# A change to a kernel

A Trainium2 kernel in Tile for eight cores. Each change is traced through the code before it is run; then its result is given, and at the end why.

## The inputs

From the reference program:

~~~python
D_MODEL = 1024
BATCH = 1
SEQ = 512
DEPTH = 2
CTX_LEN = 256
GRID_W = 64
N_EVEN = (DEPTH + 1) // 2
N_ODD = DEPTH // 2
EPS = 1e-6
M_HEADS = 4
M_HEAD_DIM = D_MODEL // M_HEADS
M_WIDTH = M_HEADS * M_HEAD_DIM
M_CHUNK = 128
M_CONV = 3
P_WINDOWS = (2, 4, 8, 16)
P_GROUPS = len(P_WINDOWS)
P_GROUP_DIM = D_MODEL // P_GROUPS
P_WIDTH = P_GROUPS * P_GROUP_DIM
AB_WIDTH = M_WIDTH + P_WIDTH
N_GATE = 4 * M_HEADS
GATE_OFF = 5 * M_WIDTH + 2 * P_WIDTH
AB_IN = GATE_OFF + N_GATE
A_HEADS = 16
A_KV_HEADS = 4
A_GROUP = A_HEADS // A_KV_HEADS
A_HEAD_DIM = D_MODEL // A_HEADS
A_WIDTH = A_HEADS * A_HEAD_DIM
A_KV_WIDTH = A_KV_HEADS * A_HEAD_DIM
A_WINDOW = 128
A_BLOCK = 128
A_BAND = A_BLOCK + 2 * A_WINDOW
ROPE_BASE = 10000.0
C_IN = 2 * A_WIDTH + 2 * A_KV_WIDTH
kernel_name = 'hybrid_mlstm_pool_swa_diffusion_trunk'
f32 = jnp.float32
_drawn_inputs = setup_float32
def setup_float32(seed: int = 0) -> dict:
    key = jax.random.key(0)
    ks = jax.random.split(key, 20)
    nrm = lambda k, shape, s: jax.random.normal(k, shape, f32) * s
    kg = jax.random.split(ks[9], 2)
    i_bias = nrm(kg[0], (N_EVEN, 2, M_HEADS), 0.1)
    f_bias = jnp.linspace(3.0, 6.0, M_HEADS, dtype=f32) + nrm(kg[1], (N_EVEN, 2, M_HEADS), 0.1)
    return {
        'x': nrm(ks[0], (BATCH, SEQ, D_MODEL), 1.0),
        'c': nrm(ks[1], (BATCH, D_MODEL), 1.0),
        'ctx': nrm(ks[2], (BATCH, CTX_LEN, D_MODEL), 1.0),
        'c_ctx': nrm(ks[3], (D_MODEL,), 1.0),
        'w_mod': nrm(ks[4], (DEPTH, D_MODEL, 3 * D_MODEL), 0.5 * D_MODEL ** -0.5),
        'b_mod': nrm(ks[5], (DEPTH, 3 * D_MODEL), 0.01),
        'g_pre': 1.0 + nrm(ks[6], (DEPTH, D_MODEL), 0.02),
        'g_post': 1.0 + nrm(ks[7], (DEPTH, D_MODEL), 0.02),
        'ab_w_in': nrm(ks[8], (N_EVEN, D_MODEL, AB_IN), D_MODEL ** -0.5),
        'ab_b_gate': jnp.stack([i_bias, f_bias], axis=2).reshape(N_EVEN, N_GATE),
        'ab_conv': nrm(ks[10], (N_EVEN, M_CONV, 2 * M_WIDTH), M_CONV ** -0.5),
        'ab_mnorm': 1.0 + nrm(ks[11], (N_EVEN, M_WIDTH), 0.02),
        'ab_pool_w': nrm(ks[12], (N_EVEN, P_GROUPS, P_GROUP_DIM, P_GROUP_DIM), P_GROUP_DIM ** -0.5),
        'ab_pool_scale': 1.0 + nrm(ks[13], (N_EVEN, P_WIDTH), 0.02),
        'ab_w_out': nrm(ks[14], (N_EVEN, AB_WIDTH, D_MODEL), AB_WIDTH ** -0.5),
        'c_w_in': nrm(ks[15], (N_ODD, D_MODEL, C_IN), D_MODEL ** -0.5),
        'c_sink': nrm(ks[16], (N_ODD, A_HEADS), 1.0),
        'c_w_out': nrm(ks[17], (N_ODD, A_WIDTH, D_MODEL), A_WIDTH ** -0.5),
    }
def setup_float32(seed=0):
    import zlib
    import numpy as np
    out = dict(_drawn_inputs(seed))
    spreads = {}
    factors = {'g_pre': 3.705, 'g_post': 7.055, 'ab_mnorm': 22.064, 'ab_pool_scale': 8.0, 'c_sink': 64.0}
    for name, (base, spread) in spreads.items():
        noise = np.random.default_rng([zlib.crc32(name.encode()), seed]).standard_normal(out[name].shape)
        drawn = base * np.exp(spread * noise) if base else spread * noise
        out[name] = __import__('jax').numpy.asarray(drawn.astype(out[name].dtype))
    for name, factor in factors.items():
        out[name] = (out[name] * factor).astype(out[name].dtype)
    return out
def setup_inputs():
    return {k: jnp.asarray(v).astype(jnp.bfloat16) for k, v in setup_float32(0).items()}
~~~

## The kernel

This version passes the check below. Parts that the changes do not touch are left out, as marked.

~~~python
from contextlib import ExitStack
import numpy as np
import ml_dtypes
import concourse.bass as bass
from concourse import mybir
from concourse.replica_groups import (
    PhysicalAddress,
    get_dma_mask_from_physical,
    logical_to_physical_core_id,
)
BF = mybir.dt.bfloat16
HF = mybir.dt.float16
F32 = mybir.dt.float32
AF = mybir.ActivationFunctionType
OP = mybir.AluOpType
ET = mybir.EngineType
AX = mybir.AxisListType
G8 = [list(range(8))]
BIG = 1.0e30
EPS = 1e-6
bf16 = ml_dtypes.bfloat16
def input_shard_spec():
    return {"w_mod": (None, None, ("core_a", "core_b", "hbm"))}
def _local_x(hf):
    return (lambda u: 255 - u) if hf == 0 else (lambda u: 256 + u)
def _local_c(hf):
    return (lambda u: 127 - u) if hf == 0 else (lambda u: 128 + u)
def _qa(r):
    return ((r + 4) % 8) * 32
def _qb(r):
    return 256 + 32 * r
def _tables():
# ... lines 33 to 36 left out
    for r in range(8):
# ... lines 38 to 52 left out
        def band(n, loc, nl):
            g = np.zeros((n, nl))
            for u in range(nl):
                t = loc(u)
                lo, hi = max(0, t - half), min(n, t + half)
                g[lo:hi, u] += 1.0 / (hi - lo)
                g[t, u] -= 1.0
            return g
        lx, lc = _local_x(hf), _local_c(hf)
        gx, gc = band(512, lx, 256), band(256, lc, 128)
        G = tg[r]
        for j in range(2):
            for i in range(128):
                G[i, j * 256:(j + 1) * 256] = gx[lx(j * 128 + i)]
        for i in range(128):
            G[i, 512:640] = gc[lc(i)]
        for i in range(8):
            G[i, 640:768] = gc[lc(i - 8)]
            G[8 + i, 768:1024] = gx[lx(i - 8)]
        for blk in range(2):
            for q in range(32):
                tq = (_qa(r), _qb(r))[blk] + q
# ... lines 75 to 87 left out
        for blk in range(2):
            for q in range(32):
# ... lines 90 to 92 left out
                for d in range(64):
                    sg = -s[d // 2] if d % 2 == 0 else s[d // 2]
                    for two in range(2):
                        tf[r, two * 64 + d, blk * 32 + q] = c[d // 2]
# ... lines 97 to 112 left out
    sb = np.concatenate([ident, swap], 1).astype(np.float16)
# ... lines 114 to 127 left out
def _peer(arm, r):
    pa = arm.pa
    log = arm.logical - arm.logical % 8 + r
    phys = logical_to_physical_core_id(log % 128, pa.node_id)
    q = PhysicalAddress.from_phys(phys, node_id=pa.node_id)
    mask = get_dma_mask_from_physical(pa.phys, q.phys)
    return dict(pid=q.pnc, routing_id=q.rid, dma_engine_mask=mask)
def _engines(arm, r):
    log = arm.logical - arm.logical % 8 + r
    phys = logical_to_physical_core_id(log % 128, arm.pa.node_id)
    q = PhysicalAddress.from_phys(phys, node_id=arm.pa.node_id)
    return bin(get_dma_mask_from_physical(q.phys, arm.pa.phys)).count("1")
def kernel(tc, ins, outs):
    nc = tc.nc
    V, A, T, S, Pl = nc.vector, nc.scalar, nc.tensor, nc.sync, nc.gpsimd
    SYNC = mybir.DependencyInfo(mybir.DependencyClass.Sync, mybir.DependencyReason.DATA)
    def after(inst, other):
        tc.add_manual_dep(inst.ins, other.ins.name, SYNC, reason="throttle")
    tan, tgn, tmn, tfn = _tables()
    sbn, sfn = _static()
    TA = nc.inline_tensor(tan, name="tab_core_a")
    TG = nc.inline_tensor(tgn, name="tab_core_g")
    TM = nc.inline_tensor(tmn, name="tab_core_m")
    TF = nc.inline_tensor(tfn, name="tab_core_f")
    SBt = nc.inline_tensor(sbn, name="tab_stat_h")
    SFt = nc.inline_tensor(sfn, name="tab_stat_f")
    NLE, EXPS = "natural_log_exp_and_others", "exp_and_others"
    with (
        tc.sbuf_pool(name="sb", bufs=1) as sb,
        tc.sbuf_pool(name="wk", bufs=2) as wk,
        tc.tile_pool(name="dr", bufs=1, space=bass.MemoryType.DRAM) as dr,
        tc.manual_schedule(engines={ET.SP, ET.Activation, ET.PE, ET.DVE, ET.Pool}),
        ExitStack() as phase,
    ):
# ... lines 162 to 164 left out
        def pst():
            return ps.tile([128, 512], F32, name="ps1", tag="ps1")
        def psh():
            return ps.tile([128, 1024], HF, name="ps1b", tag="ps1")
        def psb():
            return ps3.tile([128, 512], F32, name="pb", tag="pb")
        wz = sb.tile([128, 512], BF, name="wz")
        V.memset(wz[:], 0.0)
        def warm(n):
            pw = pst()
            for _ in range(n):
                T.matmul(pw[:], lhsT=wz[:, 0:128], rhs=wz[:], start=True, stop=True)
        WM = ins["w_mod"].rearrange("l (k p) c -> l p k c", p=128)
        wmods = [sb.tile([128, 8, 384], BF, name="wmod0", tag="wmod")]
        vrc = sb.tile([16, 128], BF, name="vrc")
        vrm = sb.tile([80, 128], BF, name="vrm")
        vrv = sb.tile([48, 128], BF, name="vrv")
        sbt = sb.tile([128, 256], HF, name="sbt")
        S.dma_start(out=vrc[0:8, :], in_=ins["c"][0].rearrange("(k p) -> k p", p=128))
        A.dma_start(out=vrc[8:16, :], in_=ins["c_ctx"].rearrange("(k p) -> k p", p=128))
        S.dma_start(out=sbt[:, 0:256], in_=SBt[:, 0:256])
        S.dma_start(out=wmods[0][:], in_=WM[0])
        A.preload_act_table_set(NLE)
        A.dma_start(out=vrm[0:48, :], in_=ins["b_mod"].rearrange("l (k p) -> (l k) p", p=128))
        A.dma_start(out=vrm[48:64, :], in_=ins["g_pre"].rearrange("l (k p) -> (l k) p", p=128))
# ... lines 190 to 192 left out
        def core_rows(tab):
            return tab[bass.ds(pid, 1)].rearrange("a p f -> (a p) f")
        x16 = sb.tile([128, 8, 1024], BF, name="x16", tag="x16")
        xt = x16[:, 0:4, :]
        xn = x16[:, 4:8, :].bitcast(HF)
        X, C = ins["x"][0], ins["ctx"][0]
        S.dma_start(out=xt[:, 1, :], in_=X[bass.ds(128 + 128 * hf, 128), :])
        S.dma_start(out=xt[:, 2, :], in_=X[bass.ds(384 * hf, 128), :])
        S.dma_start(out=xt[0:8, 3, :], in_=C[bass.ds(128 - 8 * hf, 8), :])
        S.dma_start(out=xt[8:16, 3, :], in_=X[bass.ds(256 - 8 * hf, 8), :])
        tb = sb.tile([128, 160], HF, name="tb")
        S.dma_start(out=tb[:], in_=core_rows(TA))
        S.dma_start(out=xt[:, 0, :], in_=C[bass.ds(128 * hf, 128), :])
        A.dma_start(out=vrv[:], in_=ins["ab_conv"][0].rearrange("t (c p) -> (t c) p", p=128))
        brow = sb.tile([1, 16], BF, name="brow")
        A.dma_start(out=brow[:], in_=ins["ab_b_gate"][:, :])
        tf = sb.tile([128, 192], F32, name="tf")
        Wi = ins["ab_w_in"][0].rearrange("(k p) c -> p k c", p=128)
        wv = sb.tile([128, 8, 272], BF, name="wv", tag="wv")
        wkk = sb.tile([128, 8, 256], BF, name="wkk", tag="wkk")
        wq = sb.tile([128, 8, 256], BF, name="wq", tag="wq")
        w16 = sb.tile([128, 8, 1024], BF, name="w16", tag="w16")
        woz, wug, wpg = w16[:, :, 0:512], w16[:, :, 512:768], w16[:, :, 768:1024]
        g_wv = S.dma_start(out=wv[:, :, 0:256], in_=Wi[:, :, bass.ds(2048 + h * 256, 256)])
        S.dma_start(out=wv[:, :, 256:272], in_=Wi[:, :, 7168:7184])
        S.dma_start(out=tf[:], in_=core_rows(TF))
        sinkr = sb.tile([4, 4], BF, name="sinkr")
        S.dma_start(out=vrm[64:80, :], in_=ins["g_post"].rearrange("l (k p) -> (l k) p", p=128))
        S.dma_start(out=sinkr[:], in_=ins["c_sink"][0].rearrange("(g i) -> g i", i=4))
        sf = sb.tile([128, 1024], F32, name="sf")
        sfb = sb.tile([128, 1024], BF, name="sfb", tag="PX")
        S.dma_start(out=sfb[:], in_=SFt[:])
        S.dma_start(out=wkk[:], in_=Wi[:, :, bass.ds(1024 + h * 256, 256)])
        S.dma_start(out=wq[:], in_=Wi[:, :, bass.ds(h * 256, 256)])
        identf, Jf, LE, GE = (sf[:, i * 128:(i + 1) * 128] for i in range(4))
        Gm = sb.tile([128, 1024], HF, name="Gm")
        poolw = sb.tile([128, 2, 256], BF, name="poolw")
        rowv = sb.tile([1, 512], BF, name="rowv")
        woA = sb.tile([128, 8, 1024], BF, name="woA", tag="woA")
        woB = sb.tile([128, 8, 1024], BF, name="woB", tag="woB")
        WO = ins["ab_w_out"][0].rearrange("(k p) c -> p k c", p=128)
        CW = ins["c_w_in"][0].rearrange("(k p) c -> p k c", p=128)
        CO = ins["c_w_out"][0].rearrange("(gp two i d) c -> two d gp i c", gp=2, two=2, i=4)
        cwkv = sb.tile([128, 8, 512], BF, name="cwkv")
        tm = sb.tile([128, 768], BF, name="tm")
        qz = sb.tile([128, 2, 2, 2, 4, 32], HF, name="qz")
# ... lines 239 to 243 left out
        ones_f = sb.tile([128, 128], F32, name="ones_f")
        V.memset(ones_f[:], 1.0)
        ones_b = sb.tile([128, 128], BF, name="ones_b")
        V.memset(ones_b[:], 1.0)
        epsc = sb.tile([128, 1], F32, name="epsc")
        V.memset(epsc[:], EPS)
        def rsqrt(out, ss, n, p):
            A.activation(out, ss, AF.Ln, scale=1.0 / n, bias=epsc[0:p, :])
            A.activation(out, out, AF.Exp, scale=-0.5)
        zero32 = sb.tile([32, 128], F32, name="zero32")
        V.memset(zero32[:], 0.0)
        keep = sb.tile([128, 32], F32, name="keep")
        V.memset(keep[:], 1.0)
        V.memset(keep[:, 16:17], 0.0)
        SL = sb.tile([128, 2, 2, 32], F32, name="SL")
        Pl.memset(SL[:], 0.0)
        gmask = sb.tile([128, 2, 32], F32, name="gmask")
# ... lines 261 to 264 left out
        inc_ = sb.tile([128, 33], F32, name="inc_")
        Pl.memset(inc_[:, 0:1], 0.0)
        exr = sb.tile([1, 33], F32, name="exr")
        Pl.memset(exr[:, 0:1], 0.0)
        mhalf = sb.tile([128, 4], F32, name="mhalf")
        V.memset(mhalf[:], -0.5)
        def pow_rsqrt(out, ms_):
            n = ms_.shape[-1]
            Pl.tensor_tensor(out, ms_, mhalf[:, 0:n], OP.pow)
# ... lines 274 to 276 left out
        e16 = sb.tile([128, 16], F32, name="e16")
# ... lines 278 to 280 left out
        cs = sb.tile([128, 8, 2], HF, name="cs")
        V.tensor_tensor(cs[:].rearrange("p k j -> p j k"), pcs_[:, 0:16].rearrange("p (j k) -> p j k", j=2),
                        e16[:].rearrange("p (j k) -> p j k", j=2), OP.mult)
        trig = []
        def mod_mm(l):
            pm = pst()
            for ct in range(3):
                for k in range(8):
                    T.matmul(pm[:, ct * 2:ct * 2 + 2], lhsT=wmods[l][:, k, ct * 128:(ct + 1) * 128],
                             rhs=cs[:, k, :], start=k == 0, stop=k == 7)
            return pm
        def mod_send(l):
            pm = mod_mm(l)
            mine = sb.tile([128, 6], F32, name=f"mine{l}")
            V.tensor_copy(mine[:], pm[:, 0:6])
            ev = sb.tile([128, 8, 6], F32, name=f"ev{l}")
            with tc.collective(replica_groups=G8, shared_outs=[ev[:]], sems=1) as cc:
                (rs,) = cc.sems
                inc = cc.remote_dma_broadcast_einops(ev[:], mine[:], remote_sem=rs, repeat="R p f -> S p R f")
                trig.append(cc.last_trigger)
                cc.wait_inc(rs, inc, acquire=[ev[:]])
            return ev
        def mod_finish(l, ev, eng=V):
            md = sb.tile([128, 24, 2], F32, name=f"md{l}")
# ... lines 305 to 308 left out
            gs = sb.tile([128, 2, 8], F32, name=f"gs{l}")
# ... lines 310 to 320 left out
        mkb = sb.tile([128, 2, 128], BF, name="mkb")
# ... lines 322 to 324 left out
        vc = sb.tile([128, 64], F32, name="vc")
# ... lines 326 to 329 left out
        hxT = sb.tile([128, 8, 416], HF, name="hxT")
        V.memset(hxT[:, :, 136:144], 0.0)
        V.memset(hxT[:, :, 408:416], 0.0)
        ss = sb.tile([128, 4], F32, name="ss")
        rs0 = sb.tile([128, 4], F32, name="rs0")
        junk = sb.tile([128, 1024], BF, name="junk")
        junk2 = sb.tile([128, 1024], BF, name="junk2", tag="PY")
        pT = [ps2.tile([128, 4, 512], HF, name="psT", tag="psd") for _ in range(2)]
        OFF = {0: 8, 1: 152, 2: 280}
        def sumsq(t, p, eng):
            if eng == 0:
                A.activation(junk[0:p, :], xt[0:p, t, :], AF.Square, accum_out=ss[0:p, t:t + 1])
            else:
                V.scalar_tensor_tensor(junk2[0:p, :], xt[0:p, t, :], 1.0, xt[0:p, t, :], OP.mult, OP.mult,
                                       accum_out=ss[0:p, t:t + 1])
        def dst_c(k):
            return pTc[k // 4][:, (k % 4) * 136:(k % 4 + 1) * 136]
        def turn_x(t, p):
            V.tensor_scalar(xn[0:p, t, :], xt[0:p, t, :], rs0[0:p, t:t + 1], None, OP.mult)
            for k in range(8):
                dx = pT[k // 4][:, k % 4, :]
                src = xn[0:p, t, k * 128:(k + 1) * 128]
                if t == 0:
                    T.transpose(dst_c(k)[:, 8:136], src, perm)
                elif t < 3:
                    T.transpose(dx[:, OFF[t]:OFF[t] + 128], src, perm)
                else:
                    T.transpose(dx[:, 136:152], src, permh)
                    T.transpose(dst_c(k)[:, 0:16], src, permh)
        def rs_x(t, p):
            rsqrt(rs0[0:p, t:t + 1], ss[0:p, t:t + 1], 1024, p)
        def affine(k, j, eng):
            lo, hi = ((144, 408), (0, 136))[j]
            src = dst_c(k) if j else pT[k // 4][:, k % 4, lo:hi]
            if eng:
                V.tensor_scalar(hxT[:, k, lo:hi], src, gs0[:, j, k:k + 1], md0[:, k, j:j + 1], OP.mult, OP.add)
            else:
                A.activation(hxT[:, k, lo:hi], src, AF.Identity, scale=gs0[:, j, k:k + 1], bias=md0[:, k, j:j + 1])
# ... lines 368 to 375 left out
        cvw = sb.tile([128, 12], F32, name="cvw")
# ... lines 377 to 380 left out
        def warmv(n):
            for _ in range(n):
                T.matmul(pvs[1][:], lhsT=wz[:, 0:128], rhs=wz[:], start=True, stop=True)
# ... lines 384 to 405 left out
        KX, KC = (0, 1, 6, 2, 7, 3, 5, 4), (6, 0, 7, 1, 5, 2, 3, 4)
        vown = sb.tile([128, 3, 258], HF, name="vown")
        vpar = sb.tile([128, 3, 258], HF, name="vpar")
        Pl.memset(vown[:, :, 256:258], 1.0)
        g16 = sb.tile([128, 3, 16], F32, name="g16")
        kT = sb.tile([128, 2, 384], HF, name="kT")
        kP = sb.tile([128, 2, 384], HF, name="kP")
        qT = sb.tile([128, 2, 384], HF, name="qT")
        def proj_mm(pp, w, j, k):
            T.matmul(pp[:, 0:402], lhsT=w[:, k, j * 128:(j + 1) * 128], rhs=hxT[:, k, 7:409], start=k == 0, stop=k == 7)
        cy = {}
        def conv_a(pp, ci, j, act=None):
            wp, wm = (cvw[:, tap * 4 + ci * 2 + j:tap * 4 + ci * 2 + j + 1] for tap in range(2))
            if act is not False:
                cy[ci, j] = wk.tile([128, 400], F32, name="cy1", tag="cy1")
                A.activation(cy[ci, j][:], pp[:, 1:401], AF.Identity, scale=wm)
            if act is not True:
                y1 = cy[ci, j]
                V.scalar_tensor_tensor(y1[:], pp[:, 0:400], wp, y1[:], OP.mult, OP.add)
        def conv_b(pp, dst, ci, j):
            wn = cvw[:, 8 + ci * 2 + j:8 + ci * 2 + j + 1]
            y1 = cy[ci, j]
            V.scalar_tensor_tensor(dst[:, j, 0:128], pp[:, 2:130], wn, y1[:, 0:128], OP.mult, OP.add)
            return V.scalar_tensor_tensor(dst[:, j, 128:384], pp[:, 146:402], wn, y1[:, 144:400], OP.mult, OP.add)
        def conv(pp, dst, ci, j):
            conv_a(pp, ci, j)
            return conv_b(pp, dst, ci, j)
        def v_mm(t, k, ko):
            T.matmul(pvs[t][:, 0:256], lhsT=hxT[:, k, OFF[t]:OFF[t] + 128], rhs=wv[:, k, 0:256], start=k == ko[0], stop=k == ko[-1])
        def g_mm(t, k):
            T.matmul(pgt[:, t * 16:(t + 1) * 16], lhsT=hxT[:, k, OFF[t]:OFF[t] + 128], rhs=wv[:, k, 256:272],
                     start=t == 1 and k == KX[0], stop=False, skip_group_check=True)
        for k in KX:
            v_mm(1, k, KX)
            for t in (1, 2):
                g_mm(t, k)
        A.copy(vown[:, 1, 0:256], pvs[1][:, 0:256])
        pvs[2] = pst()
        for k in KX:
            v_mm(2, k, KX)
        for k in KC:
            g_mm(0, k)
        A.copy(vown[:, 2, 0:256], pvs[2][:, 0:256])
        for t in range(3):
            T.matmul(pgt[:, t * 16:(t + 1) * 16], lhsT=ones_b[0:1, :], rhs=brow[:], start=False, stop=True, skip_group_check=True)
        V.tensor_copy(g16[:], pgt[:, 0:48].rearrange("p (t c) -> p t c", t=3))
        pvs[0] = pst()
        for k in KC:
            v_mm(0, k, KC)
        A.copy(vown[:, 0, 0:256], pvs[0][:, 0:256])
        gsel = sb.tile([128, 3, 4, 16], F32, name="gsel")
        g4 = sb.tile([128, 3, 4], F32, name="g4")
# ... lines 458 to 464 left out
        gl = sb.tile([128, 3, 2, 2], F32, name="gl")
        g4v = g4[:].rearrange("p t (d j) -> p t d j", j=2)
        fab = sb.tile([128, 3, 2], F32, name="fab")
# ... lines 468 to 470 left out
        V.tensor_copy(gl[:, :, :, 0], g4v[:, :, :, 0])
        gl_last = V.scalar_tensor_tensor(gl[:, :, :, 1], g4v[:, :, :, 1], 0.0, fab[:], OP.min, OP.subtract)
        S.dma_start(out=rowv[:, 0:256], in_=ins["ab_mnorm"][:, bass.ds(h * 256, 256)])
        S.dma_start(out=rowv[:, 256:512], in_=ins["ab_pool_scale"][:, bass.ds(h * 256, 256)])
        S.dma_start(out=woz[:, :, 0:256], in_=Wi[:, :, bass.ds(3072 + h * 256, 256)])
        g_oz = S.dma_start(out=woz[:, :, 256:512], in_=Wi[:, :, bass.ds(4096 + h * 256, 256)])
        S.dma_start(out=wpg, in_=Wi[:, :, bass.ds(6144 + h * 256, 256)])
        S.dma_start(out=wug, in_=Wi[:, :, bass.ds(5120 + h * 256, 256)])
        S.dma_start(out=Gm[:], in_=core_rows(TG))
        S.dma_start(
            out=poolw[:],
            in_=ins["ab_pool_w"][0, bass.ds(h, 1)].rearrange("a (j p) d -> p (a j) d", p=128),
        )
        after(g_oz, gl_last)
        gp_ = sb.tile([128, 3, 2, 2], F32, name="gp")
        tick = sb.tile([1, 2], F32, name="tick")
        def pair_exchange(pairs):
            with tc.collective(replica_groups=G8, shared_outs=[d[:] for d, _ in pairs], sems=len(pairs),
                               alternate_barrier_sems=True) as cc:
                for arm in tc.SwitchCoreId([mybir.EngineType.Pool]):
                    p = _peer(arm, (arm.logical % 8) ^ 1)
                    for i, (d, s) in enumerate(pairs):
                        cc.remote_dma(d[:], s[:], remote_sem=cc.sems[i], **p)
                sent = Pl.memset(tick[:, len(pairs) - 1:len(pairs)], 0.0)
                for arm in tc.SwitchCoreId([mybir.EngineType.Pool]):
                    p = _peer(arm, (arm.logical % 8) ^ 1)
                    for i, (d, s) in enumerate(pairs):
                        cc.wait_inc(cc.sems[i], bin(p["dma_engine_mask"]).count("1"), acquire=[d[:]])
            return sent
        pair_exchange([(gp_, gl)])
        prow = pst()
        T.matmul(prow[:], lhsT=ones_b[0:1, :], rhs=rowv[:], start=True, stop=True)
        wrow = sb.tile([128, 512], F32, name="wrow")
        A.activation(wrow[:, 0:256], prow[:, 0:256], AF.Copy, scale=0.25)
        A.activation(wrow[:, 256:512], prow[:, 256:512], AF.Copy, scale=0.5)
        pvt2 = pst()
        T.matmul(pvt2[:, 0:16], lhsT=vrm[64:80, :], rhs=ident[64:80, 64:80], start=True, stop=True)
        gpost = sb.tile([128, 16], F32, name="gpost")
        A.copy(gpost[:], pvt2[:, 0:16])
        def spread(name, col):
            out = sb.tile([128, 8, 96], HF, name=name)
            ov = out[:].rearrange("p k (s c) -> p k s c", s=2)
            for j in range(2):
                src = col(j).rearrange("p (k o u) -> p k o u", o=1, u=1)
                lo, hi = ((0, 32), (32, 48))[j]
                Pl.tensor_copy(ov[:, :, :, lo:hi], src.broadcast_to([128, 8, 2, hi - lo]))
            return out
        gcol0 = sb.tile([128, 2, 8], F32, name="gcol0")
        for j in range(2):
            V.tensor_tensor(gcol0[:, j, :], md0[:, 16:24, j], gpost[:, 0:8], OP.mult)
        ggB = spread("ggB", lambda j: gcol0[:, j, :])
        psk = pst()
        T.matmul(psk[0:4, 0:4], lhsT=sinkr[:], rhs=ident[0:4, 0:4], start=True, stop=True)
        skT = sb.tile([4, 4], F32, name="skT")
        A.copy(skT[:], psk[0:4, 0:4])
        glv = gl[:].rearrange("p t d j -> p j d t")
        gpv = gp_[:].rearrange("p t d j -> p j d t")
        OWNPOS = {0: {0: 1, 1: 4, 2: 5}, 1: {0: 0, 1: 3, 2: 2}}
        SLOT = (1, 3, 4, 7, 8, 13)
        YI = (0, 2, 1)
        def slots(src, dx, dy):
            V.tensor_copy(SL[:, :, 0, 16 * dx + 3:16 * dx + 14:5], src[:, :, 0, :])
            V.tensor_copy(SL[:, :, 1, 16 * dy + 1:16 * dy + 2], src[:, :, 1, 0:1])
            V.tensor_copy(SL[:, :, 1, 16 * dy + 4:16 * dy + 8:3], src[:, :, 1, 2:0:-1])
# ... lines 535 to 543 left out
        slc = sb.tile([128, 32], F32, name="slc")
        V.tensor_tensor(slc[:], SL[:, 1, 0, :], SL[:, 1, 1, :], OP.add)
        V.tensor_tensor_scan(inc_[:, 1:33], keep[:], slc[:], 0.0, OP.mult, OP.add)
        pr = pst()
        pc = pr[:, 320:352]
        T.matmul(pc, lhsT=LE, rhs=SL[:, 1, 0, :], start=True, stop=False)
        T.matmul(pc, lhsT=GE, rhs=SL[:, 1, 1, :], start=False, stop=False)
        T.matmul(pc, lhsT=ones_f[:], rhs=inc_[:, 0:32], start=False, stop=True)
        conv_b(pks_[0], kT, 1, 0)
        amz = sb.tile([128, 2, 32], F32, name="amz")
# ... lines 554 to 556 left out
        conv_a(pks_[1], 1, 1)
        pqs_ = [pst(), pst()]
        def q_mm(j, lo, hi):
            for k in range(lo, hi):
                proj_mm(pqs_[j], wq, j, k)
        q_mm(0, 0, 3)
        T.matmul(pr[0:32, 0:128], lhsT=amz[:, 0], rhs=identf, start=True, stop=False)
        T.matmul(pr[0:32, 0:128], lhsT=amz[:, 1], rhs=Jf, start=False, stop=True)
        q_mm(0, 3, 6)
        R1 = sb.tile([32, 128], F32, name="R1")
# ... lines 567 to 571 left out
        Bc = sb.tile([128, 2, 3], F32, name="Bc")
# ... lines 573 to 579 left out
        M = sb.tile([32, 128], F32, name="M")
        M2 = sb.tile([32, 128], F32, name="M2")
        V.tensor_scalar(M[:], R1[:], pr[0:32, 192:193], None, OP.max)
        V.tensor_copy(M2[:], M[:, ::-1])
        k_sent = pair_exchange([(vpar, vown), (kP, kT)])
        wmods.append(sb.tile([128, 8, 384], BF, name="wmod1", tag="wmod"))
        g_late = S.dma_start(out=wmods[1][:], in_=WM[1])
        after(g_late, k_sent)
        xres = sb.tile([96, 1024], BF, name="xres", tag="wv")
        qa = ((pid + 4) % 8) * 32
        S.dma_start(out=xres[0:32, :], in_=X[bass.ds(qa, 32), :])
        S.dma_start(out=xres[32:48, :], in_=C[bass.ds(pid * 16, 16), :])
        S.dma_start(out=xres[48:80, :], in_=X[bass.ds(256 + pid * 32, 32), :])
        S.dma_start(out=xres[80:96, :], in_=C[bass.ds(128 + pid * 16, 16), :])
        for i in range(2):
            g_wo = S.dma_start(out=woA[:, 4 * i:4 * i + 4, :], in_=WO[:, 4 * i:4 * i + 4, :])
        wob_dma = []
        for i in range(4):
            wob_dma.append(S.dma_start(out=woB[:, 2 * i:2 * i + 2, :], in_=WO[:, 8 + 2 * i:10 + 2 * i, :]))
        S.dma_start(out=tm[:], in_=core_rows(TM))
        cwz = sb.tile([128, 8, 1024], BF, name="cwz", tag="x16")
        S.dma_start(out=cwkv[:], in_=CW[:, :, 1024:1536])
        cwz_dma = []
        for i in range(4):
            g_z = S.dma_start(out=cwz[:, 2 * i:2 * i + 2, :], in_=CW[:, 2 * i:2 * i + 2, 1536:2560])
            cwz_dma.append(g_z)
        psk2 = pst()
        T.matmul(psk2[:, 0:4], lhsT=sf[0:4, 768:896], rhs=skT[:], start=True, stop=True)
        skc = sb.tile([128, 4], BF, name="skc")
        A.copy(skc[:], psk2[:, 0:4])
        spg = sb.tile([128, 3, 256], F32, name="spg")
        yb = sb.tile([128, 3, 512], HF, name="yb", tag="yb")
        msgP = sb.tile([128, 8, 96], HF, name="msgP")
        msgF = sb.tile([128, 8, 54], F32, name="msgF")
        msgM = msgF[:].bitcast(HF)
        def send_tile(t, msg, c0, eng):
            pt = psh()
            for f in range(2):
                T.transpose(pt[:, f * 128:(f + 1) * 128], yb[:, t, c0 + f * 128:c0 + (f + 1) * 128], perm)
            msgv = msg[:, :, 0:96].rearrange("p s (f c) -> p s f c", c=48)
            if t == 0:
                o_ap = msgv[:, :, :, 32:48].rearrange("p s f c -> p f s c")
                i_ap = pt[:, 0:256].rearrange("p (f s c) -> p f s c", f=2, s=8)
            else:
                o_ap = msgv[:, (t - 1) * 4:t * 4, :, 0:32].rearrange("p s f c -> p f s c")
                i_ap = pt[:, 0:256].rearrange("p (f s c) -> p f s c", f=2, s=4)
            (V.tensor_copy if eng == 0 else A.copy)(o_ap, i_ap)
        def a2a(dst, src, between=None):
            with tc.collective(replica_groups=G8, shared_outs=[dst[:]], sems=1) as cc:
                (rs,) = cc.sems
                inc = cc.remote_dma_broadcast_einops(dst[:], src[:], remote_sem=rs, rearrange="R P S F -> S P R F")
                trig.append(cc.last_trigger)
                if between:
                    between()
                cc.wait_inc(rs, inc, acquire=[dst[:]])
        PX = sb.tile([128, 1792], HF, name="PX", tag="PX")
        PY = sb.tile([128, 1280], HF, name="PY", tag="PY")
        ISC = 1.0 / 16.0
        def pmul(Pb, W, o, sp, lo, hi):
            V.scalar_tensor_tensor(Pb[:, o:o + hi - lo], sp[:, lo:hi], ISC, W[:, o:o + hi - lo], OP.mult, OP.mult)
        XB = {
# ... lines 641 to 644 left out
        YB = {
# ... lines 646 to 649 left out
        pw2 = sb.tile([128, 2, 256], HF, name="pw2")
        Pl.tensor_tensor(pw2[:], poolw[:], wrow[:, 256:512].rearrange("p (o c) -> p o c", o=1).broadcast_to([128, 2, 256]),
                         OP.mult)
        ugo = sb.tile([128, 3, 256], HF, name="ugo")
        ugh = sb.tile([16, 256], HF, name="ugh")
        ogz = sb.tile([128, 3, 512], F32, name="ogz", tag="ogz")
        ogt, szw = ogz[:, :, 0:256], ogz[:, :, 256:512]
        hh = sb.tile([128, 8, 16], HF, name="hh")
        Pl.tensor_copy(hh[:].rearrange("p k (a b) -> p k a b", b=8),
                       hxT[:, :, 0:288].rearrange("p k (a b) -> p k a b", b=144)[:, :, :, 0:8])
        def hx_mm(pp, t, w, lo, hi):
            for k in range(lo, hi):
                T.matmul(pp, lhsT=hxT[:, k, OFF[t]:OFF[t] + 128], rhs=w[:, k, :], start=k == 0, stop=k == 7)
        def ug_tile(t):
            pp = psb()[:, 0:256]
            hx_mm(pp, t, wug, 0, 8)
            A.copy(ugo[:, t, :], pp)
        Mb = [psb()]
        ozp = [psb(), psb()]
        Mb.append(psb())
        def oz_mm(t, lo, hi):
            hx_mm(ozp[t][:], t, woz, lo, hi)
        def oz_post(t):
            pp = ozp[t]
            A.activation(ogz[:, t, :], pp[:], AF.Tanh, scale=0.5)
            V.scalar_tensor_tensor(szw[:, t, :], szw[:, t, :], 1.0, pp[:, 256:512], OP.add, OP.mult)
            Pl.tensor_tensor(szw[:, t, :], szw[:, t, :], wrow[:, 0:256], OP.mult)
        def pg_tile(t):
            pp = psb()[:, 0:256]
            hx_mm(pp, t, wpg, 0, 8)
            A.activation(spg[:, t, :], pp, AF.Tanh, scale=0.5)
            V.scalar_tensor_tensor(spg[:, t, :], spg[:, t, :], 1.0, pp, OP.add, OP.mult)
        def mix_tile(t):
            pm = psb()[:, 0:256]
            for j in range(2):
                T.matmul(pm, lhsT=pooled[:, j, t * 128:(t + 1) * 128], rhs=pw2[:, j, :], start=j == 0, stop=j == 1)
            V.tensor_tensor(yb[:, t, 256:512], pm, spg[:, t, :], OP.mult)
        conv_a(pqs_[0], 0, 0, False)
        conv_b(pqs_[0], qT, 0, 0)
        conv_a(pqs_[1], 0, 1, False)
        conv_b(pqs_[1], qT, 0, 1)
        fl = sb.tile([128, 2, 3], F32, name="fl")
        WX = sb.tile([128, 1792], F32, name="WX", tag="WX")
        WY = sb.tile([128, 1280], F32, name="WY", tag="WY")
        def mb_mm(d):
            Mr = (M, M2)[d]
            for t in range(3):
                row = d * 16 + SLOT[OWNPOS[d][t]]
                T.matmul(Mb[d][:, t * 128:(t + 1) * 128],
                         lhsT=identf[0:32, row:row + 1].broadcast_to([32, 128]),
                         rhs=Mr[:], start=t == 0, stop=True, skip_group_check=True)
        def wexp(W, o, d, pos, lo, hi):
            c = (0 if pos in (1, 4, 5) else 1, d * 16 + SLOT[pos])
            A.activation(W[:, o:o + hi - lo], Mb[d][:, lo:hi], AF.Exp, scale=-1.0, bias=amz[:, c[0], c[1]:c[1] + 1])
        def mask(d, t):
            T.matmul(Mb[d][:, t * 128:(t + 1) * 128], lhsT=ident, rhs=mkb[:, d, :], start=False, stop=True, skip_group_check=True)
        mb_mm(0)
        mb_mm(1)
# ... lines 708 to 721 left out
        def score(src, t, lo, j, sp):
            T.matmul(sp[:, lo:384], lhsT=src[:, j, t * 128:(t + 1) * 128], rhs=qT[:, j, lo:384], start=j == 0, stop=j == 1)
        sps_ = [pst() for _ in range(4)]
        SS = ((kT, 0, 0), (kT, 1, 128), (kT, 2, 128), (kP, 0, 0), (kP, 1, 128), (kP, 2, 128))
# ... lines 726 to 740 left out
        wexp(WY, 512, 1, 3, 128, 256)
        A.activation(fl[:], fl[:], AF.Exp, scale=-1.0)
        ozp.append(psb())
        for j in range(2):
            score(*SS[3], j, sps_[3])
        oz_mm(0, 6, 8)
        pmul(PX, WX, 0, sps_[1], 128, 384)
        pmul(PY, WY, 512, sps_[1], 128, 256)
        sps_ += [pst(), pst()]
        for j in range(2):
            score(*SS[4], j, sps_[4])
        pmul(PX, WX, 384, sps_[2], 256, 384)
        pmul(PY, WY, 0, sps_[2], 128, 384)
        oz_post(0)
        oz_mm(1, 0, 4)
        for j in range(2):
# ... lines 757 to 761 left out
        oz_mm(1, 4, 8)
        oz_post(1)
        nd = sb.tile([128, 3, 2], F32, name="nd")
        s1 = sb.tile([128, 2, 3], F32, name="s1")
        hA = sb.tile([128, 3, 257], F32, name="hA", tag="wq")
        Pl.memset(hA[:, :, 256:257], 32.0 * EPS ** 0.5)
        pooled = sb.tile([128, 2, 384], HF, name="pooled")
        pas = {}
        def pv_tile(t):
            pas[t] = []
            for d, (Bk, Pb) in enumerate(((XB, PX), (YB, PY))):
                pa = pst()
                n = len(Bk[t])
                for i, (o, vv, vt) in enumerate(Bk[t]):
                    T.matmul(pa[:, 0:257], lhsT=Pb[:, o:o + 128], rhs=vv[:, vt, 0:257], start=i == 0, stop=i == n - 1)
                pas[t].append(pa)
        def nd_tile(t):
            p0, p1 = pas[t]
            dn = [pas[t][d][:, 256:257] for d in range(2)]
            for d in range(2):
                i = (t, YI[t])[d]
                V.scalar_tensor_tensor(nd[:, t, d:d + 1], dn[d], -1.0, fl[:, d, i:i + 1], OP.mult, OP.max)
            for d in range(2):
                V.tensor_tensor(nd[:, t, d:d + 1], dn[d], nd[:, t, d:d + 1], OP.max)
            V.reciprocal(nd[:, t, :], nd[:, t, :])
            A.activation(hA[:, t, 0:256], p0[:, 0:256], AF.Copy, scale=nd[:, t, 0:1])
        def h_tile(t):
            p1 = pas[t][1]
            V.scalar_tensor_tensor(hA[:, t, 0:256], p1[:, 0:256], nd[:, t, 1:2], hA[:, t, 0:256], OP.mult, OP.add)
            V.scalar_tensor_tensor(hA[:, t, 0:256], ogt[:, t, :], 1.0, hA[:, t, 0:256], OP.add, OP.mult)
        def norm_tile(t):
            A.activation(junk[:, 0:257], hA[:, t, :], AF.Square, scale=1.0 / 32, accum_out=s1[:, 0, t:t + 1])
            pow_rsqrt(s1[:, 1, t:t + 1], s1[:, 0, t:t + 1])
        def y_tile(t):
            V.scalar_tensor_tensor(yb[:, t, 0:256], hA[:, t, 0:256], s1[:, 1, t:t + 1], szw[:, t, :], OP.mult, OP.mult)
        pv_tile(0)
        nd_tile(0)
        pv_tile(1)
        nd_tile(1)
        h_tile(0)
        norm_tile(0)
        pv_tile(2)
        oz_mm(2, 0, 8)
        pm1 = mod_mm(1)
        nd_tile(2)
        h_tile(1)
        norm_tile(1)
        oz_post(2)
        y_tile(0)
        h_tile(2)
        norm_tile(2)
        y_tile(1)
        ug_tile(0)
        ug_tile(1)
        send_tile(0, msgM, 0, 0)
        send_tile(1, msgM, 0, 0)
        y_tile(2)
        V.tensor_copy(msgF[:, :, 48:54],
                      pm1[:, 0:6].rearrange("p (o c) -> p o c", o=1).broadcast_to([128, 8, 6]))
        ug_tile(2)
        send_tile(2, msgM, 0, 0)
        pp = psb()
        for k in range(8):
            T.matmul(pp[0:16, 0:256], lhsT=hh[:, k, :], rhs=wug[:, k, :], start=k == 0, stop=k == 7)
        A.copy(ugh[:], pp[0:16, 0:256])
        rcvP = sb.tile([128, 8, 96], HF, name="rcvP")
        rcvF = sb.tile([128, 8, 54], F32, name="rcvF")
        rcvM = rcvF[:].bitcast(HF)
        a2a(rcvF, msgF)
        after(wob_dma[2], trig[-1])
        SEGS = ((0, 32, 0), (32, 48, 1), (48, 80, 0), (80, 96, 1))
        for j in range(2):
            pp = psb()
            js = slice(j * 128, (j + 1) * 128)
            T.matmul(pp[:, 0:128], lhsT=ugo[:, 0, js], rhs=Gm[:, 512:640], start=True, stop=False)
            T.matmul(pp[:, 0:128], lhsT=ugh[:, js], rhs=Gm[0:16, 640:768], start=False, stop=True)
            T.matmul(pp[:, 128:384], lhsT=ugo[:, 1, js], rhs=Gm[:, 0:256], start=True, stop=False)
            T.matmul(pp[:, 128:384], lhsT=ugo[:, 2, js], rhs=Gm[:, 256:512], start=False, stop=False)
            T.matmul(pp[:, 128:384], lhsT=ugh[:, js], rhs=Gm[0:16, 768:1024], start=False, stop=True)
            (V.tensor_copy if j else A.copy)(pooled[:, j, :], pp[:, 0:384])
        for t in range(3):
            pg_tile(t)
# ... lines 844 to 849 left out
        def spreads():
            late["gs"] = spread("gsB", lambda j: gs1[:, j, :])
            late["sh"] = spread("shB", lambda j: md1[:, 0:8, j])
        a2a(rcvP, msgP, spreads)
        gsB, shB = late["gs"], late["sh"]
        xresT = sb.tile([128, 8, 96], HF, name="xresT")
        pxs = [psb(), psb()]
        for k in range(8):
            T.matmul(pxs[k // 4][:, (k % 4) * 96:(k % 4 + 1) * 96], lhsT=xres[:, k * 128:(k + 1) * 128],
                     rhs=ident[0:96, 0:96], start=True, stop=True)
        for a in range(2):
            A.copy(xresT[:, a * 4:a * 4 + 4, :], pxs[a][:, 0:384].rearrange("p (k c) -> p k c", k=4))
        A.preload_act_table_set(NLE)
        po = [psb(), psb()]
        def out_proj(rcv, w, first):
            for ct in range(8):
                for i in range(8):
                    hh_, f = i // 2, i % 2
                    T.matmul(po[ct // 4][:, (ct % 4) * 96:(ct % 4 + 1) * 96],
                             lhsT=w[:, i, ct * 128:(ct + 1) * 128],
                             rhs=rcv[:, 2 * hh_:2 * hh_ + 2, f * 48:(f + 1) * 48],
                             start=first and ct % 4 == 0 and i == 0, stop=not first and i == 7,
                             skip_group_check=True)
        out_proj(rcvM, woA, True)
        out_proj(rcvP, woB, False)
        warm(4)
        cwq = sb.tile([128, 8, 1024], BF, name="cwq", tag="w16")
        for i in range(4):
            g_q = S.dma_start(out=cwq[:, 2 * i:2 * i + 2, :], in_=CW[:, 2 * i:2 * i + 2, 0:1024])
            if i == 0:
                after(g_q, trig[-1])
        sq = sb.tile([128, 8, 96], BF, name="sq")
        t1 = sb.tile([128, 8, 96], HF, name="t1")
        x1 = sb.tile([128, 8, 96], HF, name="x1")
        zg = sb.tile([128, 8, 96], HF, name="zg")
        h1 = sb.tile([128, 8, 96], HF, name="h1")
        rB = sb.tile([128, 2, 96], HF, name="rB")
        lnt = sb.tile([128, 96], F32, name="lnt")
        def half(t, a):
            return t[:, a * 4:a * 4 + 4, :]
        def bck(row):
            return row.rearrange("p (o c) -> p o c", o=1).broadcast_to([128, 4, 96])
        def tok_rstd(dst):
            pss = pst()
            for k in range(8):
                T.matmul(pss[:, 0:96], lhsT=ones_b[:], rhs=sq[:, k, :], start=k == 0, stop=k == 7)
            A.activation(lnt[:], pss[:, 0:96], AF.Ln, bias=epsc[:])
            A.activation(dst, lnt[:], AF.Exp, scale=-0.5)
# ... lines 898 to 902 left out
        gcol1 = sb.tile([128, 8], F32, name="gcol1")
        V.tensor_tensor(gcol1[:], md1[:, 16:24, 0], gpost[:, 8:16], OP.mult)
        ogx = sb.tile([128, 768], F32, name="ogx", tag="ogz")
# ... lines 906 to 931 left out
        def bc(t, n):
            return t.rearrange("p (o c) -> p o c", o=1).broadcast_to([128, n, 64])
# ... lines 934 to 936 left out
        def big():
            return psp.tile([128, 2, 512], F32, name="sp", tag="sp")
# ... lines 939 to 944 left out
        kb = sb.tile([128, 2, 96], HF, name="kb")
        A.activation(kb[:], pk[:, 0:192].rearrange("p (j c) -> p j c", j=2), AF.Copy, scale=0.125)
        def proj_heads(dst, w, lo, hi):
            for j in range(lo, hi):
                for k in range(8):
                    for two in range(2):
                        c0 = (((j // 4) * 2 + two) * 4 + j % 4) * 64
                        T.matmul(dst[two * 64:two * 64 + 64, j * 64:(j + 1) * 64], lhsT=w[:, k, c0:c0 + 64],
                                 rhs=h1[:, k, 0:64], start=k == 0, stop=k == 7, tile_position=(0, two * 64))
# ... lines 954 to 958 left out
        k1 = sb.tile([128, 2, 64], F32, name="k1")
        k2 = sb.tile([128, 2, 64], F32, name="k2")
# ... lines 961 to 964 left out
        qb = sb.tile([128, 8, 64], HF, name="qb")
        A.copy(qb[:, 0:4, :], pq0[:, 0:256].rearrange("p (j c) -> p j c", j=4))
        vb = sb.tile([96, 256], HF, name="vb")
# ... lines 968 to 972 left out
        kA = sb.tile([128, 8, 2, 96], HF, name="kA", tag="PX")
        vD = dr.tile([3, 8, 32, 256], HF, name="vD")
# ... lines 975 to 979 left out
        vt = sb.tile([128, 6, 256], HF, name="vt", tag="yb")
        vt_dma = S.dma_start(out=vt[:], in_=vD[:].rearrange("k (t r) i f -> (r i) (k t) f", t=2))
        cwo = sb.tile([128, 8, 1024], BF, name="cwo", tag="woB")
# ... lines 983 to 987 left out
        q12 = sb.tile([128, 2, 8, 64], F32, name="q12", tag="WX")
        def rope_q(gp, pqi, pqs):
            gs_ = slice(gp * 4, gp * 4 + 4)
            T.matmul(pqs, lhsT=swap, rhs=qb[:, gs_, :], start=True, stop=True)
            q1, q2 = q12[:, 0, gs_, :], q12[:, 1, gs_, :]
            V.tensor_tensor(q1, pqi.rearrange("p (j c) -> p j c", j=4), bc(cosT, 4), OP.mult)
            V.tensor_tensor(q2, pqs.rearrange("p (j c) -> p j c", j=4), bc(sinT, 4), OP.mult)
            for par, eng in ((0, V), (1, Pl)):
                pr = slice(par * 64, par * 64 + 64)
                eng.tensor_tensor(qz[pr, par, gp].rearrange("p b i q -> p i b q"), q1[pr].rearrange("p i (b q) -> p i b q", b=2),
                                  q2[pr].rearrange("p i (b q) -> p i b q", b=2), OP.add)
        sm = sb.tile([128, 8], F32, name="sm")
        nm = sb.tile([128, 8], F32, name="nm")
        sps, Pts, PTs, oas = {}, {}, {}, {}
        on = sb.tile([128, 2, 4, 64], HF, name="on")
        y1 = sb.tile([128, 2, 8, 32], HF, name="y1")
        zz = sb.tile([128, 2, 512], F32, name="zz", tag="WY")
# ... lines 1005 to 1021 left out
        def soft(n):
            sv = sps[n][:].rearrange("p a b -> p (a b)")[:, 0:641]
            V.tensor_reduce(nm[:, n:n + 1], sv, axis=AX.X, op=OP.max, negate=True)
            Pt = Pts[n] = wk.tile([128, 642], HF, name="Pt", tag="Pt")
            A.activation(Pt[:, 0:641], sv, AF.Exp, bias=nm[:, n:n + 1], accum_out=sm[:, n:n + 1])
        def turn(n):
            ptp = pss_.tile([128, 1024], HF, name="ptp", tag="ptp")
            for c in range(5):
                T.transpose(ptp[:, c * 128:(c + 1) * 128], Pts[n][:, c * 128:(c + 1) * 128], ident)
            PT = PTs[n] = wk.tile([128, 640], HF, name="PT", tag="PT", bufs=3)
            (A.copy if n % 2 and n < 7 else V.tensor_copy)(PT[:], ptp[:, 0:640])
        def values(n):
            blk, g = n // 4, n % 4
            if g == 0:
                oas[blk] = pss_.tile([128, 512], F32, name="oa", tag="oa")
            vts = [blk * 2, blk * 2 + 1, 4, 5, (1 - blk) * 2]
            for c in range(5):
                T.matmul(oas[blk][:, g * 64:(g + 1) * 64], lhsT=PTs[n][:, c * 128:(c + 1) * 128],
                         rhs=vt[:, vts[c], g * 64:(g + 1) * 64], start=c == 0, stop=c == 4)
        def norm_o(blk):
            s4 = slice(blk * 4, blk * 4 + 4)
            V.reciprocal(sm[:, s4], sm[:, s4])
            V.scalar_tensor_tensor(on[:, blk], oas[blk][:, 0:256].rearrange("p (n d) -> p n d", n=4), 0.5,
                                   sm[:, s4].rearrange("p (n o) -> p n o", o=1).broadcast_to([128, 4, 64]), OP.mult, OP.mult)
        def turn_o(blk):
            poT = psp.tile([128, 2048], HF, name="poT", tag="sp")
            for g in range(4):
                T.transpose(poT[(g % 2) * 64:(g % 2) * 64 + 64, (g // 2) * 128:(g // 2 + 1) * 128], on[:, blk, g, :], ident)
            V.tensor_tensor(
                y1[:, blk], poT[:, 0:256].rearrange("p (j q) -> p j q", q=32),
                zt.rearrange("p (j b q) -> p j b q", b=2, q=32)[:, :, blk, :], OP.mult)
        fa = sb.tile([128, 2, 2, 1024], BF, name="fa", tag="woA")
        fin = sb.tile([128, 2, 256], BF, name="fin")
        s2 = sb.tile([128, 2, 2], F32, name="s2")
        tf0 = sb.tile([128, 2, 256], F32, name="tf0", tag="wkk")
        pfs = {}
        def out1(blk, part):
            if part == 0:
                pfs[blk] = big()
            pf = pfs[blk][:, 0, 0:256]
            for j in range(4 * part, 4 * part + 4):
                for c in range(4):
                    T.matmul(pf[c * 32:c * 32 + 32, :], lhsT=y1[:, blk, j, :], rhs=cwo[:, j, c * 256:(c + 1) * 256],
                             start=j == 0, stop=j == 7, tile_position=(0, c * 32))
            if part == 1:
                A.activation(junk[:, blk * 256:blk * 256 + 256], pf, AF.Square, scale=1.0 / 32, accum_out=s2[:, blk, 0:1])
                V.tensor_tensor(tf0[:, blk], pf, gg1, OP.mult)
        def out2(blk):
            pss = pss_.tile([128, 512], F32, name="pssum", tag="ptp")[:, 0:1]
            T.matmul(pss, lhsT=sf[:, 896:1024], rhs=s2[:, blk, 0:1], start=True, stop=True)
            A.activation(s2[:, blk, 1:2], pss, AF.Ln, bias=epsc[:])
            A.activation(s2[:, blk, 1:2], s2[:, blk, 1:2], AF.Exp, scale=-0.5)
            V.scalar_tensor_tensor(fin[:, blk], tf0[:, blk], s2[:, blk, 1:2], xr1[:, blk * 256:(blk + 1) * 256], OP.mult, OP.add)
# ... lines 1075 to 1077 left out
        pgx = pss_.tile([128, 512], F32, name="ptpf", tag="ptp")
# ... lines 1079 to 1085 left out
        pr1 = pss_.tile([128, 512], F32, name="ptpf", tag="ptp")
        rope_q(1, pq1[:, 256:512], pr1[:, 0:256])
        Pl.memset(fa[:], 0.0)
        pz = pss_.tile([128, 512], F32, name="oa", tag="oa")
# ... lines 1090 to 1136 left out
        def slot(r, blk, c):
            i = (r + 4 - 4 * blk) % 8
            return fa[(i % 4) * 32:(i % 4) * 32 + 32, blk, i // 4, c * 256:(c + 1) * 256]
# ... lines 1140 to 1157 left out
        O = outs[0][0]
# ... lines 1159 to 1162 left out
~~~

## The check

Each version is built for the chip and then run in the instruction-level simulator with its race detector on. The run must end, and the outputs must be finite and agree with the reference within bounds. A version can fail by a data race, a semaphore race, a deadlock, NaN or inf, wrong values, a read of memory that it has not written, or a refusal by the build. The simulator fills memory that was never written with NaN and refuses most reads of bytes that still belong to an earlier tile. Tile gives a tile its slot at its first write; tiles of one tag take their slots in the order in which the code first writes them, while other ready work may be reordered; a deadlock over slots is found when the kernel is built.

## Change 1, to the kernel above

~~~diff
--- before.py
+++ after.py
@@ -67,8 +67,9 @@
         for i in range(128):
             G[i, 512:640] = gc[lc(i)]
         for i in range(8):
-            G[i, 640:768] = gc[lc(i - 8)]
-            G[8 + i, 768:1024] = gx[lx(i - 8)]
+            for m in range(4):
+                G[32 * m + i, 640:768] = gc[lc(i - 8)]
+                G[32 * m + 8 + i, 768:1024] = gx[lx(i - 8)]
         for blk in range(2):
             for q in range(32):
                 tq = (_qa(r), _qb(r))[blk] + q
@@ -473,15 +474,15 @@
         S.dma_start(out=rowv[:, 0:256], in_=ins["ab_mnorm"][:, bass.ds(h * 256, 256)])
         S.dma_start(out=rowv[:, 256:512], in_=ins["ab_pool_scale"][:, bass.ds(h * 256, 256)])
         S.dma_start(out=woz[:, :, 0:256], in_=Wi[:, :, bass.ds(3072 + h * 256, 256)])
-        g_oz = S.dma_start(out=woz[:, :, 256:512], in_=Wi[:, :, bass.ds(4096 + h * 256, 256)])
-        S.dma_start(out=wpg, in_=Wi[:, :, bass.ds(6144 + h * 256, 256)])
+        S.dma_start(out=woz[:, :, 256:512], in_=Wi[:, :, bass.ds(4096 + h * 256, 256)])
+        g_pg = S.dma_start(out=wpg, in_=Wi[:, :, bass.ds(6144 + h * 256, 256)])
         S.dma_start(out=wug, in_=Wi[:, :, bass.ds(5120 + h * 256, 256)])
         S.dma_start(out=Gm[:], in_=core_rows(TG))
         S.dma_start(
             out=poolw[:],
             in_=ins["ab_pool_w"][0, bass.ds(h, 1)].rearrange("a (j p) d -> p (a j) d", p=128),
         )
-        after(g_oz, gl_last)
+        after(g_pg, gl_last)
         gp_ = sb.tile([128, 3, 2, 2], F32, name="gp")
         tick = sb.tile([1, 2], F32, name="tick")
         def pair_exchange(pairs):
@@ -583,11 +584,11 @@
         V.tensor_copy(M2[:], M[:, ::-1])
         k_sent = pair_exchange([(vpar, vown), (kP, kT)])
         wmods.append(sb.tile([128, 8, 384], BF, name="wmod1", tag="wmod"))
-        g_late = S.dma_start(out=wmods[1][:], in_=WM[1])
-        after(g_late, k_sent)
+        S.dma_start(out=wmods[1][:], in_=WM[1])
         xres = sb.tile([96, 1024], BF, name="xres", tag="wv")
         qa = ((pid + 4) % 8) * 32
-        S.dma_start(out=xres[0:32, :], in_=X[bass.ds(qa, 32), :])
+        g_late = S.dma_start(out=xres[0:32, :], in_=X[bass.ds(qa, 32), :])
+        after(g_late, k_sent)
         S.dma_start(out=xres[32:48, :], in_=C[bass.ds(pid * 16, 16), :])
         S.dma_start(out=xres[48:80, :], in_=X[bass.ds(256 + pid * 32, 32), :])
         S.dma_start(out=xres[80:96, :], in_=C[bass.ds(128 + pid * 16, 16), :])
@@ -651,11 +652,12 @@
         Pl.tensor_tensor(pw2[:], poolw[:], wrow[:, 256:512].rearrange("p (o c) -> p o c", o=1).broadcast_to([128, 2, 256]),
                          OP.mult)
         ugo = sb.tile([128, 3, 256], HF, name="ugo")
-        ugh = sb.tile([16, 256], HF, name="ugh")
+        ugh = sb.tile([128, 256], HF, name="ugh")
         ogz = sb.tile([128, 3, 512], F32, name="ogz", tag="ogz")
         ogt, szw = ogz[:, :, 0:256], ogz[:, :, 256:512]
-        hh = sb.tile([128, 8, 16], HF, name="hh")
-        Pl.tensor_copy(hh[:].rearrange("p k (a b) -> p k a b", b=8),
+        hh = sb.tile([128, 8, 32], HF, name="hh")
+        Pl.memset(hh[:, :, 16:32], 0.0)
+        Pl.tensor_copy(hh[:, :, 0:16].rearrange("p k (a b) -> p k a b", b=8),
                        hxT[:, :, 0:288].rearrange("p k (a b) -> p k a b", b=144)[:, :, :, 0:8])
         def hx_mm(pp, t, w, lo, hi):
             for k in range(lo, hi):
@@ -670,8 +672,12 @@
         def oz_mm(t, lo, hi):
             hx_mm(ozp[t][:], t, woz, lo, hi)
         def oz_post(t):
+            oz_tanh(t)
+            oz_silu(t)
+        def oz_tanh(t):
+            A.activation(ogz[:, t, :], ozp[t][:], AF.Tanh, scale=0.5)
+        def oz_silu(t):
             pp = ozp[t]
-            A.activation(ogz[:, t, :], pp[:], AF.Tanh, scale=0.5)
             V.scalar_tensor_tensor(szw[:, t, :], szw[:, t, :], 1.0, pp[:, 256:512], OP.add, OP.mult)
             Pl.tensor_tensor(szw[:, t, :], szw[:, t, :], wrow[:, 0:256], OP.mult)
         def pg_tile(t):
@@ -770,7 +776,7 @@
         def pv_tile(t):
             pas[t] = []
             for d, (Bk, Pb) in enumerate(((XB, PX), (YB, PY))):
-                pa = pst()
+                pa = psb() if t == 2 else pst()
                 n = len(Bk[t])
                 for i, (o, vv, vt) in enumerate(Bk[t]):
                     T.matmul(pa[:, 0:257], lhsT=Pb[:, o:o + 128], rhs=vv[:, vt, 0:257], start=i == 0, stop=i == n - 1)
@@ -802,15 +808,16 @@
         norm_tile(0)
         pv_tile(2)
         oz_mm(2, 0, 8)
-        pm1 = mod_mm(1)
-        nd_tile(2)
         h_tile(1)
         norm_tile(1)
-        oz_post(2)
+        nd_tile(2)
         y_tile(0)
+        oz_tanh(2)
         h_tile(2)
+        oz_silu(2)
         norm_tile(2)
         y_tile(1)
+        pm1 = mod_mm(1)
         ug_tile(0)
         ug_tile(1)
         send_tile(0, msgM, 0, 0)
@@ -822,22 +829,23 @@
         send_tile(2, msgM, 0, 0)
         pp = psb()
         for k in range(8):
-            T.matmul(pp[0:16, 0:256], lhsT=hh[:, k, :], rhs=wug[:, k, :], start=k == 0, stop=k == 7)
-        A.copy(ugh[:], pp[0:16, 0:256])
+            m = 32 * (k % 4)
+            T.matmul(pp[m:m + 32, 0:256], lhsT=hh[:, k, :], rhs=wug[:, k, :], start=k < 4, stop=k >= 4, tile_position=(0, m))
+        A.copy(ugh[:], pp[:, 0:256])
         rcvP = sb.tile([128, 8, 96], HF, name="rcvP")
         rcvF = sb.tile([128, 8, 54], F32, name="rcvF")
         rcvM = rcvF[:].bitcast(HF)
         a2a(rcvF, msgF)
-        after(wob_dma[2], trig[-1])
+        after(cwz_dma[0], trig[-1])
         SEGS = ((0, 32, 0), (32, 48, 1), (48, 80, 0), (80, 96, 1))
         for j in range(2):
             pp = psb()
             js = slice(j * 128, (j + 1) * 128)
             T.matmul(pp[:, 0:128], lhsT=ugo[:, 0, js], rhs=Gm[:, 512:640], start=True, stop=False)
-            T.matmul(pp[:, 0:128], lhsT=ugh[:, js], rhs=Gm[0:16, 640:768], start=False, stop=True)
+            T.matmul(pp[:, 0:128], lhsT=ugh[:, js], rhs=Gm[:, 640:768], start=False, stop=True)
             T.matmul(pp[:, 128:384], lhsT=ugo[:, 1, js], rhs=Gm[:, 0:256], start=True, stop=False)
             T.matmul(pp[:, 128:384], lhsT=ugo[:, 2, js], rhs=Gm[:, 256:512], start=False, stop=False)
-            T.matmul(pp[:, 128:384], lhsT=ugh[:, js], rhs=Gm[0:16, 768:1024], start=False, stop=True)
+            T.matmul(pp[:, 128:384], lhsT=ugh[:, js], rhs=Gm[:, 768:1024], start=False, stop=True)
             (V.tensor_copy if j else A.copy)(pooled[:, j, :], pp[:, 0:384])
         for t in range(3):
             pg_tile(t)
~~~

### Trace

1. The diff, hunk by hunk.
   - `_tables`: halo rows of `G` repeated at partitions 32m..32m+15, m = 0..3, columns 640:1024.
   - Load throttle: `after(..., gl_last)` moves from the second `woz` load to the `wpg` load, both in `w16`.
   - Second throttle: `after(g_late, k_sent)` moves from `wmods[1]` to the first `xres` load.
   - `ugh` grows from 16 to 128 partitions. `hh` grows to [128, 8, 32], with a Pool memset of columns 16:32.
   - `oz_post` splits into `oz_tanh` and `oz_silu`.
   - `pv_tile(2)` takes its two PSUM tiles from tag `pb`, not `ps1`.
   - Reorder: `nd_tile(2)` follows `norm_tile(1)`, `oz_tanh(2)` precedes `h_tile(2)`, `oz_silu(2)` follows it, and `mod_mm(1)` moves behind `y_tile(1)`.
   - Halo product in four column tiles; third throttle moves from `wob_dma[2]` to `cwz_dma[0]`; the `Gm` halo matmuls contract over 128 rows.

2. Halo table. For m = 0 the rows are the old ones: 0..7 hold `gc` in 640:768 and 8..15 hold `gx` in 768:1024. For m = 3 they are 96..103 and 104..111, inside 128. Could the copies land on columns read for something else? Columns 0:512 serve `ugo[:, 1]` and `ugo[:, 2]`, and 512:640 serve `ugo[:, 0]`; the halo columns are 640 onward, so there is no overlap. The old product needed row 8 to be zero in 640:768, so untouched entries were zero there. The allocation of `tg` is left out. `S.dma_start(out=Gm[:], in_=core_rows(TG))` fills all 128 rows, so the wider read is of written bytes.

3. Halo operand. `hh[:, :, 0:16]` is split by b=8 into [128, 8, 2, 8], the same shape as the source slice from `hxT`. Columns 16:32 come from `Pl.memset(hh[:, :, 16:32], 0.0)`. Together all 32 columns are written before the PE reads, and the two Pool writes are disjoint. The cost is 256 bytes per partition; `ugh` costs nothing, because fewer partitions reserve the same bytes.

4. Halo matmul by trips.
   - k = 0: m = 0, output partitions 0..31, `start` true, `stop` false.
   - k = 3: m = 96, partitions 96..127, `start` true.
   - k = 4: m = 0, `start` false, `stop` true, adding k = 0 and k = 4.
   - k = 7: m = 96, adding k = 3 and k = 7.

   Does the start at k = 1 wipe the open sum of k = 0 in the same bank? The Trainium skill's PSUM page gives the trn2 zero region as the bank times the 32-partition quadrants written, and calls groups in different quadrants independent. M is 32, so each start clears one quadrant. The bits of quadrant 0 stay set and k = 4 accumulates. Operands have K = 128 and a column tile equal to the output start (0, 32, 64, 96), which is what the TensorE page requires. These are column tiles only, which that page's PSUM companion allows in one bank; the row-tile collision does not arise.

5. Halo result. `A.copy(ugh[:], pp[:, 0:256])` reads 128 partitions, all written: four quadrants of 32. Row 32m+i of `ugh` is the partial sum over k = m and m+4 for halo token i when i < 16, and zero when i ≥ 16. Contracting with `Gm[:, 640:768]` adds the four partials against the same weights, giving the old total. Rounding is now to fp16 on four partials rather than one sum, a small change. The accumulation flags of the `Gm` matmuls are unchanged, and K = 128 is legal.

6. The `pb` slots. Pool depths are left out. Could the two new tiles make a cycle? First writes now run Mb0, Mb1, ozp0, ozp1, pa20, pa21, ozp2, then `ug_tile`. Mb0 and Mb1 are last read by the `wexp` calls, and `oz_post(0)` and `oz_post(1)` end ozp0 and ozp1, all printed before `pv_tile(0)`. So at pa20 every earlier tile has had its readers issued. pa20, pa21 and ozp2 are live together: three. Mb0, Mb1 and ozp0 are likely already live together, because Mb0 and Mb1 are both built before, and `oz_mm(0, 6, 8)` only ends the product into ozp0, whose earlier parts are left out and likely stand ahead of the last `wexp` calls. A pool that carried those carries these. `ug_tile(0)` is written after `h_tile(2)` and `oz_silu(2)`, so pa20, pa21 and ozp2 have all had their reads ahead of any reuse. 257 fp32 fit one bank.

7. The `ps1` slots. The sequence becomes pa00, pa01, pa10, pa11, pm1, then the three `psh` tiles. `pm1` lives until the `msgF[:, :, 48:54]` copy, across `send_tile(0)` and `send_tile(1)`, as its span did already. The earlier pa tiles are read by `nd_tile` and `h_tile` of t = 0 and 1, all issued before `mod_mm(1)`. No slot waits on a later instruction.

8. The reordered arithmetic. `h_tile(2)` reads `ogt[:, 2]`; `oz_tanh(2)` writes both halves of `ogz[:, 2, :]` earlier in the text. `oz_silu(2)` needs the tanh half and `ozp[2]`, which `oz_mm(2, 0, 8)` filled. `y_tile(2)` reads `szw[:, 2]` after the Pool multiply. Is `hA[:, 2]` written before `h_tile(2)`? `nd_tile(2)` writes it by `A.activation(hA[:, t, 0:256], ...)`, still ahead. Pool order is pow(1), szw multiply, pow(2), and none waits on a later V instruction: pow(1) feeds `y_tile(1)`, while the multiply needs only `oz_silu(2)`, placed before it. `fl`, `s1` and `nd` use separate columns per t.

9. Throttles one and two. `gl_last` precedes the `wpg` load in program order, and `w16` has no earlier tile, so an unthrottled `woz` harms nobody. `wmods[1]` shares tag `wmod` with `wmods[0]`, whose reader is `mod_mm(0)`, issued far earlier; Tile still tracks that release without `after`. `xres` reuses `wv`, last read by the v and gate matmuls. `k_sent` is a Pool memset behind sends of `vown` and `kT`; nothing in that chain needs a load queued after `xres`.

10. Throttle three points forward: `cwz_dma[0]` on SP waits for the later Pool trigger of `a2a(rcvF, msgF)`. Does that trigger need something queued behind it on SP? It needs `msgF`, hence `yb`, `pm1` and so `wmods[1]`, `woz`, `wrow`; all are issued before `cwz_dma[0]`. Held behind it are the rest of `cwz` and then `cwq`, used only in the second layer. `woB`, `tm` and `cwkv`, formerly held, now go earlier: `woB` is the first tile of its tag, and `tm` and `cwkv` have untagged slots. No cycle. Any other use of `cwz_dma` is left out.

11. Weighing. The riskiest new access is the full-height read of `pp` into `ugh`, and the line that closes it is `T.matmul(pp[m:m + 32, 0:256], ...)` with m covering all four quadrants and `hh` padded by zeros. Next is `psb()` in `pv_tile(2)`, closed by its readers preceding `ug_tile(0)`. What remains is unseen: pool depths, SBUF slack of 256 bytes, and hidden uses of the lists. The forecast is a pass.

Verdict before the run: it passes the check (chance of passing: 87 in 100).

### Result

The version passed the check.

## Why change 1 passed

A near version read memory that it had not written, or went out of bounds:

~~~text
concourse.bass_interp.WorkerFailure: Worker process crashed during simulation: 1 (exit code 1), 2 (exit code 1), 3 (exit code 1), 4 (exit code 1), 5 (exit code 1), 6 (exit code 1), 7 (exit code 1), 8 (exit code 1)
Worker 1 raised RuntimeError: Attempt to read data for sbuf tensor ogz_3663 (id: 95) accessed memory that's uninitialized
(The other workers' errors are in this exception's `raised`, and on stderr.)
~~~

From that version to this one:

~~~diff
--- before.py
+++ after.py
@@ -673,6 +673,10 @@
             hx_mm(ozp[t][:], t, woz, lo, hi)
         def oz_post(t):
+            oz_tanh(t)
+            oz_silu(t)
+        def oz_tanh(t):
+            A.activation(ogz[:, t, :], ozp[t][:], AF.Tanh, scale=0.5)
+        def oz_silu(t):
             pp = ozp[t]
-            A.activation(ogz[:, t, :], pp[:], AF.Tanh, scale=0.5)
             V.scalar_tensor_tensor(szw[:, t, :], szw[:, t, :], 1.0, pp[:, 256:512], OP.add, OP.mult)
             Pl.tensor_tensor(szw[:, t, :], szw[:, t, :], wrow[:, 0:256], OP.mult)
@@ -809,6 +813,7 @@
         nd_tile(2)
         y_tile(0)
+        oz_tanh(2)
         h_tile(2)
-        oz_post(2)
+        oz_silu(2)
         norm_tile(2)
         y_tile(1)
~~~

The easiest place to break is the reordered tail of tile 2. `h_tile(2)` reads `ogt[:, 2, :]`, which is `ogz[:, 2, 0:256]`. Only the Tanh activation writes those columns. In the passing version `oz_tanh(2)` stands before `h_tile(2)`. `oz_silu(2)`, which multiplies in place in `ogz[:, 2, 256:512]`, may follow, because `h_tile(2)` does not touch that half and `y_tile(2)` reads it later.

The near version kept the Tanh inside `oz_post(2)` and called it after `h_tile(2)`. Its run stopped with "sbuf tensor ogz_3663 ... accessed memory that's uninitialized". The message names the tensor, not the reader. In the printed code the one read of `ogz` ahead of its write is the second `V.scalar_tensor_tensor` of `h_tile(2)`, since tiles 0 and 1 are served by `oz_post(0)` and `oz_post(1)`, both earlier. The two differing places move only the Tanh, and the error goes.

The rule comes from the code and the message: the write must stand ahead of the read in program order, because a dependency runs from an earlier write to a later read. The kernel before the change had the whole `oz_post(2)` ahead of `h_tile(2)`.

The halo product also holds. The Trainium skill's PSUM page states that a start clears the written bits only in its bank and in the 32-partition quadrants it writes, so the four starts leave each other's sums alone.

On a chip. No chip run of this version is shown, and a pass in the simulator leaves that open.

The trace in hindsight. The forecast was right. Step 8 decided it: it found `oz_tanh(2)` ahead of the read of `ogt[:, 2]`, the line the near version lacked, although step 11 ranked the read of `pp` into `ugh` as riskier. Step 10 is false in "`woB`, `tm` and `cwkv`, formerly held": the old throttle sat on `wob_dma[2]`, so two of the four `woB` loads, `wob_dma[0]` and `wob_dma[1]`, were never held. Its conclusion stands. Step 6 goes too far in "all printed before `pv_tile(0)`", since only one `wexp` call is printed. It rested on left-out lines for pool depths and the other `wexp` calls, step 2 for how `tg` is allocated; the result settles these doubts for the simulator, along with the slot order and the throttles.

To carry over. When an activation is moved among tile steps, check for each half of its output that the write still precedes the first reader; a helper that fills two halves may have to be split if their readers lie on both sides of the new place.
